# A change to a kernel

A Trainium2 kernel in raw Bass. Each change is traced through the code before it is run; then its result is given, and at the end why.

## The inputs

From the reference program:

~~~python
D_MODEL = 1024
BATCH = 1
SEQ = 1024
DEPTH = 2
DEC_BATCH = 1
DEC_SEQ = 64
PAST_LEN = 128
CHUNK = 64
D_CONV = D_MODEL
CONV_W = 3
RET_HEADS = 4
RET_DK = D_MODEL // 8
RET_DV = D_MODEL // 4
D_QK = RET_HEADS * RET_DK
D_RV = RET_HEADS * RET_DV
IN_SIZES = (D_CONV, D_CONV, D_CONV, D_CONV, D_QK, D_QK, D_RV, D_RV, D_MODEL, D_MODEL)
D_IN = sum(IN_SIZES)
ROPE_BASE = 10000.0
EPS = 1e-6
kernel_name = "gated_shortconv_retention_stream_step"
_drawn_inputs = setup_inputs
def setup_inputs(seed: int = 0) -> dict:
    key = jax.random.key(seed)
    ks = jax.random.split(key, 12)
    f32 = jnp.float32
    x_prompt = jax.random.normal(ks[0], (BATCH, SEQ, D_MODEL), f32)
    x_sample = jax.random.normal(ks[1], (DEC_BATCH, DEC_SEQ, D_MODEL), f32)
    state_conv = jax.random.normal(ks[2], (DEPTH, DEC_BATCH, CONV_W - 1, D_CONV), f32)
    state_ret = 0.5 * jax.random.normal(ks[3], (DEPTH, DEC_BATCH, RET_HEADS, RET_DK, RET_DV), f32)
    norm_g = 1.0 + 0.02 * jax.random.normal(ks[4], (DEPTH, D_MODEL), f32)
    w_in = jax.random.normal(ks[5], (DEPTH, D_MODEL, D_IN), f32) * D_MODEL ** -0.5
    conv_w = jax.random.normal(ks[6], (DEPTH, CONV_W, D_CONV), f32) * CONV_W ** -0.5
    w_a = jax.random.normal(ks[7], (DEPTH, D_CONV, D_MODEL), f32) * D_CONV ** -0.5
    w_r = jax.random.normal(ks[8], (DEPTH, D_RV, D_MODEL), f32) * D_RV ** -0.5
    w_o = jax.random.normal(ks[9], (DEPTH, D_MODEL, D_MODEL), f32) * D_MODEL ** -0.5
    final_g = 1.0 + 0.02 * jax.random.normal(ks[10], (D_MODEL,), f32)
    return {"x_prompt": x_prompt, "x_sample": x_sample, "state_conv": state_conv,
            "state_ret": state_ret, "norm_g": norm_g, "w_in": w_in, "conv_w": conv_w,
            "w_a": w_a, "w_r": w_r, "w_o": w_o, "final_g": final_g}
def setup_inputs(seed=0):
    import zlib
    import numpy as np
    out = dict(_drawn_inputs(seed))
    spreads = {}
    factors = {}
    for name, (base, spread) in spreads.items():
        noise = np.random.default_rng([zlib.crc32(name.encode()), seed]).standard_normal(out[name].shape)
        drawn = base * np.exp(spread * noise) if base else spread * noise
        out[name] = __import__('jax').numpy.asarray(drawn.astype(out[name].dtype))
    for name, factor in factors.items():
        out[name] = (out[name] * factor).astype(out[name].dtype)
    return out
~~~

## The kernel

This version passes the check below. Parts that the changes do not touch are left out, as marked.

~~~python
import concourse.bass as bass
from concourse import mybir
from contextlib import ExitStack
F32 = mybir.dt.float32
F32R = mybir.dt.float32r
BF16 = mybir.dt.bfloat16
ALU = mybir.AluOpType
ACT = mybir.ActivationFunctionType
P = 128
D = 1024
KT = D // P
SEQ, DEC, PAST = 1024, 64, 128
LAYERS = 2
HEADS, DK, DV = 4, 128, 256
CHUNK = 128
NCH = SEQ // CHUNK
SAMP = SEQ
TAIL = SAMP + DEC
COLS = TAIL
U_SAMP = SEQ + 2
BANK = 512
# ... lines 22 to 25 left out
EPS = 1e-6
Y_POOL = (2, 5)
Y_DVE = (0, 1, 3, 4, 6, 7, 8)
HC, B_, C_, ZA, Q_, K_, V_, ZR, GA, GR = 0, 1024, 2048, 3072, 4096, 4608, 5120, 6144, 7168, 8192
# ... lines 30 to 32 left out
NPAR = 96
NG = 4
PAIRS = [(kind, m) for m in range(KT) for kind in "AB"] + [(kind, h) for h in range(HEADS) for kind in "VZK"] \
    + [("G", m) for m in range(NG // 2, KT)]
NP = len(PAIRS)
U_G, U_A, U_R, U_O, NU = 0, NG, NG + 8, NG + 16, NG + 24
# ... lines 39 to 42 left out
def pair_columns(n):
    kind, m = PAIRS[n]
    return {"A": (HC + m * P, C_ + m * P), "B": (B_ + m * P, ZA + m * P), "V": (V_ + m * DV, V_ + m * DV + P),
# ... lines 46 to 74 left out
ACT_OUTS = [NG + sum(len(stores_of(i)) for i in range(n) if PAIRS[i][0] == "G") for n in range(NP + 1)]
def pair_count(l, n):
    return l * ((NP + 1 - n % 2) // 2) + n // 2 + 1
def build(nc, x_prompt, x_sample, state_conv, state_ret, norm_g, w_in, conv_w, w_a, w_r, w_o, final_g,
          rope_c, head_c, ident_c, y_prompt, y_sample, conv_p, ret_p, conv_s, ret_s, x_keep):
    with ExitStack() as ctx:
# ... lines 81 to 85 left out
        def place(name, shape, dtype, offset=None):
            n = 2 if dtype == BF16 else 4
            for s in shape[1:]:
                n *= s
            if offset is None:
                offset = at[0]
                at[0] += (n + 31) // 32 * 32
            return nc.alloc_sbuf_tensor_at(name, shape, dtype, offset=base + offset)
        TILE = COLS * 4
        QUAD = 4 * TILE
        QB12, QB11, QB21, QB22, QT = 0, QUAD, 2 * QUAD, 3 * QUAD, 4 * QUAD
        quad_at = {B11: QB11, B21: QB21, B22: QB22, T1_: QT, T2_: QT + QUAD, T3_: QT + 2 * QUAD, T4_: QT + 3 * QUAD, "B12": QB12}
        t_hi, t_lo, t_raw = {}, {}, {}
        for i, a in quad_at.items():
            t_hi[i] = place(f"t{i}_hi", [P, 4, HALF], F32R, offset=a)
            t_lo[i] = place(f"t{i}_lo", [P, 4, HALF], F32R, offset=a + QUAD // 2)
            if i in (T1_, T2_, T3_, T4_):
                t_raw[i] = place(f"t{i}_raw", [P, 4, HALF], F32, offset=a + QUAD // 2)
        at[0] = 8 * QUAD
        x_rows = place("x_rows", [P, NCH, D], F32, offset=QT)
        x = place("x", [P, KT, COLS], F32, offset=QT + 2 * QUAD)
        row_squares = place("row_squares", [P, NCH + 1, D], BF16, offset=QB12)
        x_end = place("x_end", [P, KT, COLS], F32, offset=0)
        y_rows = place("y_rows", [P, NCH + 1, D], F32, offset=KT * TILE)
        E = [place(f"e{b}", [P, COLS], F32, offset=QB12 + b * TILE) for b in range(4)]
        def split_tiles(name, places):
            return [(place(f"{name}_hi{k}", [P, COLS], F32R, offset=a), place(f"{name}_lo{k}", [P, COLS], F32R, offset=a + TILE),
                     place(f"{name}_raw{k}", [P, COLS], F32, offset=a + TILE)) for k, a in enumerate(places)]
        prod = split_tiles("prod", [QT + k * 2 * TILE for k in range(KT)])
        merged = split_tiles("m", [QT + k * 2 * TILE for k in range(KT)])
        raw_at = at[0]
        at[0] += 4 * P * KT * 4
        ring = at[0]
        at[0] += 7 * 4 * P * 4 * 2
        w_pair = [place(f"w_pair{b}", [P, 2, KT, P], F32, offset=raw_at + b * 2 * P * KT * 4) for b in range(2)]
        w_raw = [place(f"w_raw{s}", [P, D], F32, offset=raw_at + s * D * 4) for s in range(2)]
        s_hi = [place(f"s_hi{j}", [P, 4, P], F32R, offset=ring + j * 4096) for j in range(7)]
        s_lo = [place(f"s_lo{j}", [P, 4, P], F32R, offset=ring + j * 4096 + 2048) for j in range(7)]
        w_hi = [place(f"w_hi{s}", [P, D], F32R, offset=ring + s * 8192) for s in range(2)]
        w_lo = [place(f"w_lo{s}", [P, D], F32R, offset=ring + s * 8192 + 4096) for s in range(2)]
        u_at = at[0]
        U = place("U", [P, COLS + 8], F32)
        X0 = U[:, 2:2 + COLS]
        x1_t = place("X1", [P, COLS], F32)
        X1 = x1_t[:, :]
        XB = (X0, X1)
        par_rows = place("par_rows", [P, P], F32, offset=u_at + 64)
        snaps_at = at[0]
        snap = [place(f"snap{i}", [P, HALF], F32) for i in range(4)]
        acc = place("acc", [P, COLS], F32, offset=snaps_at)
        sq = place("sq", [P, COLS], F32, offset=snaps_at + TILE)
        xs = [[place(f"xs{b}{j}", [P, COLS], F32, offset=a + j * TILE) for j in range(2)]
              for b, a in enumerate((snaps_at, ring + 4 * 4096))]
        gate_in = [place(f"a_in{j}", [P, COLS], F32, offset=snaps_at + j * TILE) for j in range(2)]
        S_hi = place("S_hi", [P, NCH - 1, DV], F32R, offset=snaps_at)
        sums_at = at[0]
        sA = place("sA", [P, 4, P], F32)
        sB = place("sB", [P, 4, P], F32)
        hc = place("hc", [P, HEADS, NHC], F32, offset=sums_at)
        junk = [place(f"junk{c}", [P, DV], BF16, offset=sums_at + HEADS * NHC * 4 + c * 512) for c in range(4)]
        at[0] = max(at[0], sums_at + HEADS * NHC * 4 + 2048)
        rs_at = at[0]
        rs = place("rs", [P, COLS], F32)
        decayed = place("decayed", [P, NCH, CHUNK], F32, offset=rs_at)
        ident = place("ident", [P, P], F32)
        ones = place("ones", [P, P], F32)
        par = place("par", [P, NPAR], F32)
        conv_keep = place("conv_keep", [P, 2, 2, KT], F32)
        sums = place("sums", [P, 9], F32)
        means = place("means", [P, 9], F32)
# ... lines 156 to 160 left out
        I = ident[:, :]
# ... lines 162 to 166 left out
        z = [place(f"z{v}", [P, COLS], F32, offset=QB12 + v * TILE) for v in range(2)]
        K_lo = place("K_lo", [P, NCH, DK], F32R, offset=QB12 + 2 * TILE)
        Pr_hi = place("Pr_hi", [P, NCH, CHUNK], F32R, offset=QB12 + 2 * TILE + 4096)
        Pr = place("Pr", [P, NCH + 1, CHUNK], F32, offset=QB12 + 2 * TILE + 4096)
        V_lo = place("V_lo", [P, NCH, DV], F32R, offset=ring + 4 * 4096)
        Pr_lo = place("Pr_lo", [P, NCH, CHUNK], F32R, offset=ring + 6 * 4096)
# ... lines 173 to 177 left out
        V_hi = [place(f"V_hi{b}", [P, NCH, DV], F32R, offset=a) for b, a in enumerate((v0_at, v1_at))]
        V = [place(f"V{b}", [P, NCH + 1, DV], F32, offset=a) for b, a in enumerate((v0_at, v1_at))]
        K_hi = place("K_hi", [P, NCH, DK], F32R, offset=k_at)
        K = place("K", [P, NCH + 1, DK], F32, offset=k_at)
        S = place("S", [P, NCH + 2, DV], F32, offset=s_at)
        S_lo = place("S_lo", [P, NCH - 1, DV], F32R, offset=s_at)
        o = split_tiles("o", [QB22, QB11, QB22 + 2 * TILE, QB11 + 2 * TILE, QB12 + 2 * TILE, ring + 4 * 4096,
                              QB21, QB21 + 2 * TILE])
        a_out = X1
        ps = ctx.enter_context(nc.psum_tensor("ps", [P, 8, BANK], F32))
        psf = ps[:, :, :].rearrange("p b n -> p (b n)")
        def slot(s):
            return ps[:, 3 * s:3 * s + 3, 0:THIRD]
        def region(r):
            return ps[:, r:r + 2, 0:PART]
        def parts(a):
            return a.rearrange("p (c n) -> p c n", n=PART)
        def slot_pieces(s):
            return ((ps[:, 3 * s:3 * s + 2, 0:THIRD], lambda a: a[:, 0:2 * THIRD].rearrange("p (c n) -> p c n", c=2)),
                    (ps[:, 3 * s + 2, 0:LAST], lambda a: a[:, 2 * THIRD:COLS]))
# ... lines 198 to 204 left out
        k_s = ps[0:DEC, 5, 0:DK]
        v_s = ps[0:DEC, 5, DK:DK + DV]
        score_s = ps[0:DEC, 5, DK + DV:DK + DV + DEC]
        kv_s = ps[:, 5, 0:DV]
        out_s = ps[0:DEC, 5, DV:2 * DV]
        o_s = ps[:, 6, 0:2 * DEC].rearrange("p (v n) -> p v n", v=2)
        def sem(name):
            return ctx.enter_context(nc.semaphore(name))
        ident_loaded, consts_loaded, ones_set = sem("ident_loaded"), sem("consts_loaded"), sem("ones_set")
        rows_loaded = [sem(f"rows_loaded{c}") for c in range(NCH + 1)]
        set_once, act_table = sem("set_once"), sem("act_table")
        params_turned, params_ready = sem("params_turned"), sem("params_ready")
        rows_turned, rows_squared = sem("rows_turned"), sem("rows_squared")
        x_cols_act, x_cols_dve = sem("x_cols_act"), sem("x_cols_dve")
# ... lines 219 to 234 left out
        act_high, act_ready = sem("act_high"), sem("act_ready")
# ... lines 236 to 238 left out
        mean_ready, norm_power, diag_ready = sem("mean_ready"), sem("norm_power"), sem("diag_ready")
# ... lines 240 to 263 left out
        def chunk_cols(c):
            return (c * CHUNK, CHUNK) if c < NCH else (SAMP, DEC)
# ... lines 266 to 272 left out
        def _(sp):
# ... lines 274 to 276 left out
            sp.dma_start(x1_t[0:DEC, 0:D], x_sample[0]).then_inc(rows_loaded[NCH], 16)
# ... lines 278 to 287 left out
                sp.dma_start(w_raw[u % 2][:, :].rearrange("p (k n) -> p k n", k=KT), column_tile(w, l, col)).then_inc(raw_loaded[u % 2], 16)
            def prepared(l, n):
                g = l * NP + n
                sp.wait_ge(s_added, 4 * g + 4)
                sp.wait_ge(s_low_dve, 3 * g + 3)
            def load_pair(l, n):
                if n >= 2:
                    prepared(l, n - 2)
                elif n == 0:
                    sp.wait_ge(weights_split, l * NU + U_G + NG)
                for i, col in enumerate(pair_columns(n)):
                    sp.dma_start(w_pair[n % 2][:, i, :, :], column_tile(w_in, l, col)).then_inc(pair_loaded[n % 2], 16)
            def load_xs(l, k):
                b = 1 - k % 2
                if k >= 2:
                    sp.wait_ge(t_added, 4 * (4 * l + k - 1))
                for j in range(2):
                    sp.wait_ge(x_stored[k + 4 * j], 16 * (l + 1))
                    sp.dma_start(xs[b][j][:, :], x_keep[:, k + 4 * j, :]).then_inc(xs_loaded[b], 16)
            def store_pair(l, n):
                for i, (what, m, b) in enumerate(stores_of(n)):
                    if what in ("ga", "gr"):
                        sp.wait_ge(out_act, l * ACT_OUTS[NP] + ACT_OUTS[n] + i + 1)
                    else:
                        sp.wait_ge(out_dve, l * DVE_OUTS[NP] + DVE_OUTS[n] + i + 1)
                    sp.dma_start(kept[what][m], E[b][:, :]).then_inc(e_stored[b], 16)
            def load_kv(l, h):
                kept_there(sp, "k", l, h)
# ... lines 316 to 333 left out
            def gate_there(what, l, m):
                if m < NG // 2:
                    sp.wait_ge(g0_stored[what == "gr"], 16 * (NG // 2 * l + m + 1))
# ... lines 337 to 348 left out
            def load_merge(l, m):
                if m == 0:
                    sp.wait_ge(a_gated, l * KT + KT)
                elif m == 1:
# ... lines 353 to 363 left out
            def load_x(l, m):
                sp.wait_ge(x_stored[m], 16 * (l + 1))
                if l < LAYERS - 1:
                    if m < 2:
                        sp.wait_ge(merged_sum, l * KT + KT - 1 + m)
                    else:
                        sp.wait_ge(x_stored[m - 2], 16 * (l + 2))
                        sp.wait_ge(act_ready, (l + 1) * KT + m - 1)
# ... lines 372 to 384 left out
            for l in range(LAYERS):
# ... lines 386 to 393 left out
                for idx in range(2, NG):
# ... lines 395 to 400 left out
                for i in range(2, NG):
                    store_gate(l, i)
                for n in range(NP):
                    if n + 2 < NP:
                        load_pair(l, n + 2)
                    elif n + 2 == NP:
# ... lines 407 to 474 left out
                if l == LAYERS - 1:
# ... lines 476 to 479 left out
                    sp.dma_start(X1[:, 0:D], final_g.rearrange("(a n) -> a n", a=1).to_broadcast([P, D])).then_inc(g_loaded, 16)
# ... lines 481 to 483 left out
                for m in range(KT):
                    if m + 2 < KT:
                        load_unit(l, U_O + m + 2)
                    elif l < LAYERS - 1:
# ... lines 488 to 493 left out
            for c in (0, 1, 3, 4, 2, 6, 7, 5, 8):
# ... lines 495 to 500 left out
                else:
                    sp.dma_start(y_sample[0], y_rows[0:DEC, c, :]).then_inc(y_stored, 16)
# ... lines 503 to 506 left out
        def _(pool):
# ... lines 508 to 512 left out
            def split(l, idx):
# ... lines 514 to 518 left out
                elif u >= 2:
                    pool.wait_ge(unit_done, u - 1)
                tt(w_hi[s][:, :], w_raw[s][:, :], zero[:, 0:1].to_broadcast([P, D]), ALU.add).then_inc(weights_hi, 1)
                pool.wait_ge(weights_hi, u + 1)
                tt(w_lo[s][:, :], w_raw[s][:, :], w_hi[s][:, :].bitcast(F32), ALU.subtract).then_inc(weights_split, 1)
            def quadrant(l, n, i, k):
                return w_pair[n % 2][:, i, 4 * k:4 * k + 4, :]
            def low(l, n, j, src):
                g = l * NP + n
                pool.wait_ge(s_high, 7 * g + j + 1)
                tt(s_lo[j][:, :, :], src, s_hi[j][:, :, :].bitcast(F32), ALU.subtract).then_inc(s_low_pool, 1)
            def prepare_first(l, n):
# ... lines 531 to 536 left out
                tt(sA[:, :, :], quadrant(l, n, 1, 0), quadrant(l, n, 1, 1), ALU.add).then_inc(s_added, 1)
# ... lines 538 to 550 left out
            def norm_rstd(k):
                pool.wait_ge(mean_ready, k + 1)
                tt(power[:, :], means[:, :], neg_half[:, :], ALU.pow).then_inc(norm_power, 1)
            def o_pow(n, part, rows, c0, count):
                pool.wait_ge(o_mean, 3 * n + part + 1)
                tt(power[0:rows, c0:c0 + count], means[0:rows, c0:c0 + count],
                   neg_half[0:rows, c0:c0 + count], ALU.pow).then_inc(o_power, 1)
            for l in range(LAYERS):
# ... lines 559 to 565 left out
                for idx in range(2, NG):
# ... lines 567 to 572 left out
                for h in range(HEADS):
                    hn = l * HEADS + h
                    split(l, U_A + 2 * h + 2)
                    o_pow(hn, 0, DEC, 8, 1)
# ... lines 577 to 583 left out
            norm_rstd(LAYERS)
            pool.wait_ge(g_loaded, 16)
            for i, c in enumerate(Y_POOL):
                pool.wait_ge(y_scaled, i + 1)
                tt(y_rows[:, c, :], y_rows[:, c, :], X1[:, 0:D], ALU.mult).then_inc(y_gained, 1)
        @block.scalar
        def _(act):
            act.dma_start(par_rows[PG:PG + 16, :], norm_g.rearrange("l (k p) -> (l k) p", p=P)).then_inc(consts_loaded, 16)
            act.dma_start(par_rows[PW:PW + 48, :], conv_w.rearrange("l w (k p) -> (l w k) p", p=P)).then_inc(consts_loaded, 16)
            act.dma_start(par_rows[PS:PS + 32, :], state_conv.rearrange("l b r (k p) -> (l b r k) p", p=P)).then_inc(consts_loaded, 16)
# ... lines 594 to 610 stand in the diff
            def high_h(l, k, src):
                scale = par[:, PG + l * KT + k:PG + l * KT + k + 1]
                for half, i in enumerate((B11, "B12") if k < 4 else (B21, B22)):
                    do(t_hi[i][:, k % 4, :], src[:, half * HALF:(half + 1) * HALF], ACT.Copy, scale=scale).then_inc(act_high, 1)
            def copy_rstd(k):
                act.wait_ge(rstd_spread, k + 1)
                do(rs[:, 0:SEQ], psf[:, 4 * BANK:4 * BANK + SEQ], ACT.Copy).then_inc(rstd_copied, 1)
                do(rs[:, SEQ:COLS], ps[:, 7, 0:DEC], ACT.Copy).then_inc(rstd_copied, 1)
            def scale_xs(l, k):
                b = 1 - k % 2
                act.wait_ge(xs_loaded[b], 32 * (2 * l + k // 2 + 1))
                m = PG + l * KT + k
                do(xs[b][0][:, :], xs[b][0][:, :], ACT.Copy, scale=par[:, m:m + 1]).then_inc(xs_scaled, 1)
            def high_t(l, k):
                for i, order in ((T1_, 1), (T3_, 2), (T2_, 3), (T4_, 4)):
                    act.wait_ge(t_added, 16 * l + 4 * k + order)
                    do(t_hi[i][:, k, :], t_raw[i][:, k, :], ACT.Copy).then_inc(t_high, 1)
            def gate_first(l, i):
                act.wait_ge(g_scaled, 16 * l + i + 1)
                do(XB[i % 2], XB[i % 2], ACT.Sigmoid).then_inc(out_act, 1)
            def high_w(l, n, j):
                g = l * NP + n
                src = {M1: (0, 0), M2: (0, 1), M4: (1, 1)}.get(j)
                if n == 0:
                    if j < 4:
                        act.wait_ge(unit_done, l * NU + (U_G + NG - 1 if j < 2 else U_G + NG))
# ... lines 637 to 640 left out
                if src is not None:
                    act.wait_ge(pair_loaded[n % 2], 32 * pair_count(l, n))
                    a = w_pair[n % 2][:, src[0], 4 * src[1]:4 * src[1] + 4, :]
# ... lines 644 to 646 left out
                do(s_hi[j][:, :, :], a, ACT.Copy).then_inc(s_high, 1)
            def take(l, n, i):
# ... lines 649 to 654 left out
                do(parts(snap[i][:, :]), region((0, 4, 0, 0)[i]), ACT.Copy).then_inc(snapped, 1)
            def swap(l, n, j):
# ... lines 657 to 659 left out
                do(E[2 + j][0:64, :], E[j][64:128, :], ACT.Copy).then_inc(swapped, 1)
                do(E[2 + j][64:128, :], E[j][0:64, :], ACT.Copy).then_inc(swapped, 1)
            def finish(l, n):
                kind, m = PAIRS[n]
                t = l * KT + m
                if kind == "A":
                    act.wait_ge(u_ready, t + 1)
                    own = par[:, PW + l * 24 + 16 + m:PW + l * 24 + 16 + m + 1]
                    do(X1[:, 0:SEQ], U[:, 2:2 + SEQ], ACT.Identity, scale=own)
                    do(X1[:, SAMP:TAIL], U[:, 2 + U_SAMP:2 + U_SAMP + DEC], ACT.Identity, scale=own).then_inc(conv_first, 1)
                elif kind == "B":
                    act.wait_ge(za_scaled, t + 1)
                    do(E[1][:, :], E[3][:, :], ACT.Sigmoid).then_inc(za_gate, 1)
                elif kind == "Z":
                    for j in range(2):
                        act.wait_ge(z_scaled, 2 * (l * HEADS + m) + j + 1)
                        do(XB[1 - j], E[2 + j][:, :], ACT.Sigmoid).then_inc(z_gate, 1)
                elif kind == "K":
                    swap(l, n, 1)
                elif kind == "G":
                    for j, b in enumerate(pair_buffers(n)):
                        act.wait_ge(g_scaled, 16 * l + 2 * m + j + 1)
                        do(E[b][:, :], E[b][:, :], ACT.Sigmoid).then_inc(out_act, 1)
            def high_prod(l, k):
                act.wait_ge(prod_loaded[k], 16 * (l + 1))
                do(prod[k][0][:, :], prod[k][2][:, :], ACT.Copy).then_inc(prod_high, 1)
            def take_a(l, m):
# ... lines 687 to 692 left out
                for psum, cols in slot_pieces(0):
                    i = do(cols(a_out), psum, ACT.Copy)
                i.then_inc(a_taken, 1)
            def squares(n, part, rows, c0, srcs):
                act.wait_ge(o_squared, 3 * n + part)
                for j, src in enumerate(srcs):
                    i = do(junk[j][0:rows, :], src, ACT.Square, accum_out=sums[0:rows, c0 + j:c0 + j + 1])
                i.then_inc(o_squared, 1)
            def high_q(l, h):
                act.wait_ge(q_loaded, 16 * (l * HEADS + h + 1))
                act.wait_ge(b_done, (l * HEADS + h) * NB)
                do(q_hi[:, :], qT[:, 0:SEQ], ACT.Copy).then_inc(q_high, 1)
            def high_state(hn, part):
                a, b = ((0, 3), (3, NCH - 1))[part]
                act.wait_ge(scanned, hn * NCH + b + 1)
                do(S_hi[:, a:b, :], S[:, a:b, :], ACT.Copy).then_inc(s_state_high, 1)
            def high_o(l, k):
                act.wait_ge(o_loaded[k], 16 * (l + 1))
                do(o[k][0][:, :], o[k][2][:, :], ACT.Copy).then_inc(o_high, 1)
            def high_m(l, m):
                act.wait_ge(merged_sum, l * KT + m + 1)
                do(merged[m][0][:, :], gate_in[m % 2][:, :], ACT.Copy).then_inc(m_high, 1)
            for l in range(LAYERS):
# ... lines 716 to 723 stand in the diff
                high_t(l, 1)
                gate_first(l, 1)
                scale_xs(l, 2)
                high_t(l, 2)
                scale_xs(l, 3)
                high_t(l, 3)
                high_w(l, 0, M1)
                high_w(l, 0, M2)
                for i in range(2, NG - 1):
                    gate_first(l, i)
                for j in (M5, M6, M3, M7, M4):
                    high_w(l, 0, j)
                for i in range(max(2, NG - 1), NG):
# ... lines 737 to 768 left out
                for h in range(HEADS):
# ... lines 770 to 775 left out
                    do(K_hi[:, :, :], by_chunk(sm_a), ACT.Identity, scale=hc[:, h, KDEC:KDEC + 1]).then_inc(k_high, 1)
# ... lines 777 to 780 left out
                    do(V_hi[h % 2][:, :, 0:P], by_chunk(sm_a), ACT.Copy).then_inc(v_high, 1)
# ... lines 782 to 787 left out
                    do(Pr_hi[:, :, :], decayed[:, :, :], ACT.Copy).then_inc(pr_high, 1)
                    act.wait_ge(b_done, hn * NB + S_V1 + 1)
                    do(V_hi[h % 2][:, :, P:DV], by_chunk(sm_b), ACT.Copy).then_inc(v_high, 1)
                    act.wait_ge(c_done, hn * NC_ + C_X + 1)
                    do(K[0:DEC, NCH, :], k_s, ACT.Identity, scale=hc[0:DEC, h, KDECS:KDECS + 1])
                    do(V[h % 2][0:DEC, NCH, :], v_s, ACT.Copy).then_inc(sample_copied, 1)
# ... lines 794 to 796 left out
                    squares(hn, 0, DEC, 8, [out_s])
# ... lines 798 to 808 left out
                for v in range(2):
                    do(o[6 + v][0][:, :], z[v][:, :], ACT.Copy).then_inc(o_high, 1)
                for m in range(KT):
                    high_m(l, m)
                for m in range(KT):
                    act.wait_ge(o_taken, l * KT + m + 1)
                    src = XB[m % 2] if l < LAYERS - 1 else x_end[:, m, :]
                    if l < LAYERS - 1:
                        high_h(l + 1, m, src)
                    if m == 0:
                        act.wait_ge(m_ready, l * KT + KT)
                        do(acc[:, :], src, ACT.Square).then_inc(squared, 1)
                    elif m < KT - 1:
                        act.wait_ge(ssq_added, l * (KT - 1) + m - 1)
                        do(sq[:, :], src, ACT.Square).then_inc(squared, 1)
            act.wait_ge(norm_power, LAYERS + 1)
            for c in Y_POOL:
                act.wait_ge(y_turned, c + 1)
                a = 2 * BANK * (c % 3)
                do(y_rows[:, c, :], psf[:, a:a + D], ACT.Copy, scale=power[:, c:c + 1]).then_inc(y_scaled, 1)
        @block.vector
        def _(dve):
            V_ = nc.vector
            tt, stt = V_.tensor_tensor, V_.scalar_tensor_tensor
            wrote = [0]
            def done(i):
                i.then_inc(dve_wrote, 1)
                wrote[0] += 1
                return wrote[0]
            def after(n):
                dve.wait_ge(dve_wrote, n)
            V_.memset(means[:, :], 1.0).then_inc(set_once, 1)
            for c in (1, 3, 5, 7, NCH):
                dve.wait_ge(rows_turned, c + 1)
# ... lines 843 to 852 stand in the diff
            dve.wait_ge(x_cols_dve, 5)
            def low_h(l, k, src):
                scale = par[:, PG + l * KT + k:PG + l * KT + k + 1]
                for half, i in enumerate((B11, "B12") if k < 4 else (B21, B22)):
                    dve.wait_ge(act_high, 2 * (l * KT + k) + half + 1)
                    r = stt(t_lo[i][:, k % 4, :], src[:, half * HALF:(half + 1) * HALF], scale,
                            t_hi[i][:, k % 4, :].bitcast(F32), ALU.mult, ALU.subtract)
                r.then_inc(act_ready, 1)
            def norm_means(l):
                dve.wait_ge(norm_summed, l + 1)
                V_.tensor_scalar(means[:, 0:NCH], ps[:, 3, 0:NCH], 1.0 / D, EPS, ALU.mult, ALU.add)
                d = done(V_.tensor_scalar(means[0:DEC, 8:9], ps[0:DEC, 3, 8:9], 1.0 / D, EPS, ALU.mult, ALU.add))
                after(d)
                stt(means[:, 0:NCH], ps[:, 3, 16:16 + NCH], 1.0 / D, means[:, 0:NCH], ALU.mult, ALU.add)
                stt(means[0:DEC, 8:9], ps[0:DEC, 3, 24:25], 1.0 / D, means[0:DEC, 8:9], ALU.mult, ALU.add).then_inc(mean_ready, 1)
            def norm_diag(k):
                dve.wait_ge(norm_power, k + 1)
                if k:
                    dve.wait_ge(x_stored[KT - 2], 16 * (k + 1))
                tt(X0[:, 0:SEQ].rearrange("p (c n) -> p c n", n=P), I[:, None, :].to_broadcast([P, NCH, P]),
                   power[:, 0:NCH, None].to_broadcast([P, NCH, P]), ALU.mult)
                V_.tensor_scalar(X0[0:DEC, SAMP:TAIL], I[0:DEC, 0:DEC], power[0:DEC, 8:9], None, ALU.mult).then_inc(diag_ready, 1)
            def combine_t(l, k):
                a, b = xs[1 - k % 2]
                gain = par[:, PG + l * KT + k + 4:PG + l * KT + k + 5]
                dve.wait_ge(xs_scaled, 4 * l + k + 1)
                t1, t2, t3, t4 = (t_raw[i][:, k, :] for i in (T1_, T2_, T3_, T4_))
                b11, b12, x21, x22 = a[:, 0:HALF], a[:, HALF:COLS], b[:, 0:HALF], b[:, HALF:COLS]
                tt(t1, b12, b11, ALU.subtract).then_inc(t_added, 1)
                stt(t3, x22, gain, b12, ALU.mult, ALU.subtract).then_inc(t_added, 1)
                dve.wait_ge(t_added, 16 * l + 4 * k + 1)
                stt(t2, x22, gain, t1, ALU.mult, ALU.subtract).then_inc(t_added, 1)
                dve.wait_ge(t_added, 16 * l + 4 * k + 3)
                stt(t4, x21, gain, t2, ALU.mult, ALU.subtract).then_inc(t_added, 1)
            def low_t(l, k):
                dve.wait_ge(t_added, 16 * l + 4 * k + 4)
                for order, i in enumerate((T1_, T3_, T2_, T4_)):
                    dve.wait_ge(t_high, 16 * l + 4 * k + order + 1)
                    r = tt(t_lo[i][:, k, :], t_raw[i][:, k, :], t_hi[i][:, k, :].bitcast(F32), ALU.subtract)
                r.then_inc(t_ready, 1)
            def gate_first(l, i):
# ... lines 894 to 896 left out
                if i >= 2:
                    dve.wait_ge(g0_stored[j], 16 * (NG // 2 * l + i // 2))
                elif j == 1 and l:
                    dve.wait_ge(x_stored[KT - 1], 16 * (l + 1))
                b0, b3 = G_BANKS[j][0], G_BANKS[j][3]
                tt(parts(XB[j][:, 0:3 * PART]), ps[:, b0:b0 + 3, 0:PART], parts(rs[:, 0:3 * PART]), ALU.mult)
                i = tt(XB[j][:, 3 * PART:COLS], ps[:, b3, 0:PART], rs[:, 3 * PART:COLS], ALU.mult)
                i.then_inc(g_scaled, 1)
            def low_w(l, n, j):
                g = l * NP + n
                dve.wait_ge(s_high, 7 * g + j + 1)
                src = w_pair[n % 2][:, 1, 4:8, :] if j == M4 else (sA if j == M3 else sB)[:, :, :]
                tt(s_lo[j][:, :, :], src, s_hi[j][:, :, :].bitcast(F32), ALU.subtract).then_inc(s_low_dve, 1)
            def combine(l, n, q):
# ... lines 911 to 918 left out
                tt(parts(out), psum, kept_part, ALU.add).then_inc(combined, 1)
            def tap(w, back):
                for out, u, n in ((0, 2, SEQ), (SAMP, 2 + U_SAMP, DEC)):
                    i = stt(X1[:, out:out + n], U[:, u - back:u - back + n], par[:, w:w + 1], X1[:, out:out + n], ALU.mult, ALU.add)
                return i
            def conv_input(l, n):
# ... lines 925 to 929 left out
                if m == 0:
                    for j in range(2):
                        dve.wait_ge(g0_stored[j], 16 * NG // 2 * (l + 1))
                    dve.wait_ge(conv_stored, 64 * l)
                    dve.wait_ge(set_once, 2)
                after(d)
                tt(U[:, 2:2 + SEQ], E[0][:, 0:SEQ], E[1][:, 0:SEQ], ALU.mult)
                d = done(tt(U[:, 2 + U_SAMP:2 + U_SAMP + DEC], E[0][:, SAMP:TAIL], E[1][:, SAMP:TAIL], ALU.mult))
                after(d)
                V_.tensor_copy(conv_keep[:, 0, :, m], U[:, SEQ:2 + SEQ])
                V_.tensor_copy(conv_keep[:, 1, :, m], U[:, U_SAMP + DEC:2 + U_SAMP + DEC]).then_inc(conv_kept, 1)
                s = PS + l * 16 + m
                V_.tensor_copy(U[:, 2 + SEQ:3 + SEQ], par[:, s:s + 1])
                V_.tensor_copy(U[:, 3 + SEQ:4 + SEQ], par[:, s + 8:s + 9]).then_inc(u_ready, 1)
# ... lines 944 to 950 left out
            def finish(l, n):
# ... lines 952 to 962 left out
                elif kind == "V":
                    for b in range(2):
                        tt(E[b][:, :], E[b][:, :], rs[:, :], ALU.mult).then_inc(out_dve, 1)
                elif kind == "Z":
# ... lines 967 to 972 left out
                elif kind == "K":
# ... lines 974 to 977 left out
                    for j in range(2):
# ... lines 979 to 983 left out
                        tt(E[2 + j][:, :], E[j][:, :], E[2 + j][:, :], ALU.add).then_inc(out_dve, 1)
                elif kind == "G":
# ... lines 986 to 995 left out
            def mean(hn, part, rows, c0, count):
                h = hn % HEADS
                dve.wait_ge(o_squared, 3 * hn + part + 1)
                V_.tensor_scalar(means[0:rows, c0:c0 + count], sums[0:rows, c0:c0 + count], hc[0:rows, h, OA_:OA_ + 1],
                                 EPS, ALU.mult, ALU.add).then_inc(o_mean, 1)
            def normalise(hn, part, rows, c0, count, src):
                h = hn % HEADS
                dve.wait_ge(o_power, 3 * hn + part + 1)
                d = done(V_.tensor_scalar(rstds[0:rows, c0:c0 + count], power[0:rows, c0:c0 + count], hc[0:rows, h, OB_:OB_ + 1],
                                          None, ALU.mult))
                after(d)
                i = tt(V[h % 2][0:rows, c0:c0 + count, :], src, rstds[0:rows, c0:c0 + count, None].to_broadcast([rows, count, DV]), ALU.mult)
                i.then_inc((c_free, a_free, b_free)[part], 1)
# ... lines 1009 to 1019 left out
            def scan(l, h, c):
                small = by_value((sm_a, sm_b)[c // 4])
                if c == 0:
                    i = V_.tensor_copy(S[:, 0, :], small[:, 0, :])
                else:
                    i = stt(S[:, c, :], S[:, c - 1, :], hc[:, h, G128:G128 + 1], small[:, c % 4, :], ALU.mult, ALU.add)
                return i
            def low_state(hn, part):
                a, b = ((0, 3), (3, NCH - 1))[part]
                dve.wait_ge(s_state_high, 2 * hn + part + 1)
                tt(S_lo[:, a:b, :], S[:, a:b, :], S_hi[:, a:b, :].bitcast(F32), ALU.subtract).then_inc(s_state_split, 1)
            def low_o(l, k, src):
                dve.wait_ge(o_high, l * KT + k + 1)
                tt(o[k][1][:, :], src, o[k][0][:, :].bitcast(F32), ALU.subtract).then_inc(o_ready, 1)
            for l in range(LAYERS):
# ... lines 1035 to 1049 stand in the diff
                for i in range(2, NG):
                    gate_first(l, i)
                for j in (M3, M7, M4):
                    low_w(l, 0, j)
                for n in range(NP):
                    more = n + 1 < NP
                    if n and PAIRS[n - 1][0] == "A":
                        conv_input(l, n - 1)
                        combine(l, n, 0)
                        taps_done[0] = conv_taps(l, n - 1)
                    else:
# ... lines 1061 to 1073 left out
                for h in range(HEADS):
# ... lines 1075 to 1104 left out
                    tt(Pr[0:DEC, NCH, 0:DEC], score_s, hc[0:DEC, h, MASK:MASK + DEC], ALU.mult).then_inc(c_free, 1)
# ... lines 1106 to 1120 left out
                    stt(S[:, NCH, :], S[:, NCH + 1, :], hc[:, h, G64:G64 + 1], kv_s, ALU.mult, ALU.add).then_inc(sample_state, 1)
                    mean(hn, 0, DEC, 8, 1)
                    normalise(hn, 0, DEC, 8, 1, out_s[:, None, :])
# ... lines 1124 to 1136 left out
                for m in range(KT):
# ... lines 1138 to 1144 left out
                    tt(gate_in[m % 2][:, :], gate_in[m % 2][:, :], XB[m % 2], ALU.add).then_inc(merged_sum, 1)
                    dve.wait_ge(m_high, l * KT + m + 1)
                    tt(merged[m][1][:, :], gate_in[m % 2][:, :], merged[m][0][:, :].bitcast(F32), ALU.subtract).then_inc(m_ready, 1)
                for m in range(KT):
# ... lines 1149 to 1151 left out
                    for psum, cols in slot_pieces(m % 2):
                        i = tt(cols(xm), psum, cols(xm), ALU.add)
# ... lines 1154 to 1161 left out
                    if 0 < m < KT - 1:
# ... lines 1163 to 1165 left out
                        tt(acc[:, :], acc[:, :], sq[:, :], ALU.add).then_inc(ssq_added, 1)
                norm_means(l)
            dve.wait_ge(norm_power, LAYERS + 1)
            dve.wait_ge(g_loaded, 16)
            for c in Y_DVE:
                dve.wait_ge(y_turned, c + 1)
                n = P if c < NCH else DEC
                a = 2 * BANK * (c % 3)
                stt(y_rows[0:n, c, :], psf[0:n, a:a + D], power[0:n, c:c + 1], X1[0:n, 0:D], ALU.mult, ALU.mult).then_inc(y_read, 1)
        @block.tensor
# ... lines 1176 to 1181 stand in the diff
                    pe.wait_ge((x_cols_act, x_cols_dve)[c % 2], c // 2)
                _, n = chunk_cols(c)
                src = x_rows[:, c, :] if c < NCH else X1[0:DEC, 0:D]
                for k in range(KT):
# ... lines 1186 to 1193 stand in the diff
                pe.wait_ge(o_taken, KT * (l + 1))
                for t, squares in enumerate((acc, sq)):
                    pe.wait_ge(ssq_added, l * (KT - 1) + KT - 2 + t)
                    for c in range(NCH + 1):
                        a, n = chunk_cols(c)
                        i = mm(ps[0:n, 3, 16 * t + c:16 * t + c + 1], squares[:, a:a + n], ones[:, 0:1], start=True, stop=True)
                i.then_inc(norm_summed, 1)
            def norm_spread(l):
                pe.wait_ge(diag_ready, l + 1)
                for c in range(NCH):
                    mm(psf[:, 4 * BANK + c * P:4 * BANK + (c + 1) * P], ones[:, :], X0[:, c * P:(c + 1) * P], start=True, stop=True)
                mm(ps[:, 7, 0:DEC], ones[0:DEC, :], X0[0:DEC, SAMP:TAIL], start=True, stop=True).then_inc(rstd_spread, 1)
            def gate_unit(l, i_):
                j, u = i_ % 2, l * NU + U_G + i_
                pe.wait_ge(weights_split, u + 1)
                if i_ == 0 and l:
                    pe.wait_ge(o_taken, KT * (l - 1) + KT - 1)
                if i_ == 1:
                    pe.wait_ge(rstd_copied, 2 * (l + 1))
                if i_ >= 2:
# ... lines 1214 to 1224 stand in the diff
                                   src[:, k % 4, (blk % 2) * PART:(blk % 2 + 1) * PART],
                                   start=(k == 0 and t == 0), stop=(k == KT - 1 and t == 2))
                i.then_inc(unit_done, 1)
            def product(l, n, j):
                r, operand = REGION[j], (B11, B21, T1_, T2_, B22, T3_, T4_)[j]
                for k in range(4):
                    for t, (s, b) in enumerate(((s_hi, t_hi), (s_hi, t_lo), (s_lo, t_hi))):
                        for p in range(2):
                            i = mm(ps[:, r + p, 0:PART], s[j][:, k, :], b[operand][:, k, p * PART:(p + 1) * PART],
                                   start=(FRESH[j] and k == 0 and t == 0), stop=(k == 3 and t == 2),
                                   skip_group_check=True)
                i.then_inc(product_done, 1)
            def pair(l, n):
                g = l * NP + n
                if n == 0:
                    pe.wait_ge(g_scaled, 16 * l + NG - 1)
# ... lines 1241 to 1245 left out
                if n == 0:
                    pe.wait_ge(g_scaled, 16 * l + NG)
# ... lines 1248 to 1265 left out
            def row_tile(u, slot_, k, tiles):
                hi, lo = tiles[k][0], tiles[k][1]
                for t, (w, b) in enumerate(((w_hi, hi), (w_hi, lo), (w_lo, hi))):
                    for c, cn in enumerate((THIRD, THIRD, LAST)):
                        i = mm(ps[:, 3 * slot_ + c, 0:cn], w[u % 2][:, k * P:(k + 1) * P], b[:, c * THIRD:c * THIRD + cn],
# ... lines 1271 to 1277 left out
            def turn_keys(l, h):
# ... lines 1279 to 1283 left out
                for c in range(NCH):
                    i = turn(by_chunk(sm_a)[:, c, :], kT[:, c * CHUNK:(c + 1) * CHUNK], I)
                i.then_inc(a_done, 1)
            def turn_values(l, h, v):
# ... lines 1288 to 1293 left out
                for c in range(NCH):
                    i = turn(out[:, c, :], vT[v][:, c * CHUNK:(c + 1) * CHUNK], I)
# ... lines 1296 to 1304 left out
            def sample_batch(l, h):
                pe.wait_ge(c_free, 2 * (l * HEADS + h))
                mm(score_s, kT[:, SAMP:TAIL], qT[:, SAMP:TAIL], start=True, stop=True)
                turn(k_s, kT[:, SAMP:TAIL], I)
                for v in range(2):
                    i = turn(v_s[:, v * P:(v + 1) * P], vT[v][:, SAMP:TAIL], I)
# ... lines 1311 to 1319 left out
            def sample_output(l, h):
# ... lines 1321 to 1323 left out
                mm(kv_s, K[0:DEC, NCH, :], V[h % 2][0:DEC, NCH, :], start=True, stop=True)
                mm(out_s, Pr[0:DEC, NCH, 0:DEC], V[h % 2][0:DEC, NCH, :], start=True, stop=False)
# ... lines 1326 to 1341 left out
            def turn_output_sample(hn):
                pe.wait_ge(b_free, 5 * hn + 2)
                pe.wait_ge(a_free, 3 * hn + 3)
                pe.wait_ge(c_free, 2 * hn + 2)
                for v in range(2):
                    i = mm(o_s[:, v, :], V[hn % 2][0:DEC, NCH, v * P:(v + 1) * P], I[0:DEC, 0:DEC], start=True, stop=True)
                i.then_inc(b_done, 1)
            def turn_output(hn, v):
                pe.wait_ge(b_free, 5 * hn + 3 + v)
                for c in range(NCH):
                    i = turn(by_chunk(sm_b)[:, c, :], V[hn % 2][:, c, v * P:(v + 1) * P], I)
# ... lines 1353 to 1361 stand in the diff
                for h in range(HEADS):
                    hn = l * HEADS + h
                    for step in range(2 * KT):
                        m, k = 2 * h + step // KT, step % KT
                        u = l * NU + U_A + m
                        if step == 0:
                            turn_keys(l, h)
                        elif step == 3:
                            turn_values(l, h, 0)
                        elif step == 5 and h:
                            turn_output_sample(hn - 1)
                            turn_output(hn - 1, 0)
                        elif step == 7 and h:
                            turn_output(hn - 1, 1)
                        elif step == 8:
                            scores(l, h)
                        elif step == 9:
                            turn_values(l, h, 1)
                            sample_batch(l, h)
                        elif step == 11:
                            keys_by_values(l, h, 0)
                        elif step == 12:
                            keys_by_values(l, h, 1)
                        elif step == 14:
                            sample_output(l, h)
                        elif step == 15:
# ... lines 1388 to 1434 left out
            pe.wait_ge(mean_ready, LAYERS + 1)
            for c in range(NCH + 1):
                if c - 3 in Y_POOL:
                    pe.wait_ge(y_scaled, Y_POOL.index(c - 3) + 1)
                elif c >= 3:
                    pe.wait_ge(y_read, Y_DVE.index(c - 3) + 1)
                a, n = chunk_cols(c)
                for k in range(KT):
                    o_ = 2 * BANK * (c % 3) + k * P
                    i = turn(psf[0:n, o_:o_ + P], x_end[:, k, a:a + n], I)
                i.then_inc(y_turned, 1)
_INS = ["x_prompt", "x_sample", "state_conv", "state_ret", "norm_g", "w_in", "conv_w", "w_a", "w_r", "w_o", "final_g"]
_OUTS = [(1, SEQ, D), (1, DEC, D), (LAYERS, 1, 2, D), (LAYERS, 1, HEADS, DK, DV),
         (LAYERS, 1, 2, D), (LAYERS, 1, HEADS, DK, DV)]
def shape_constants(np):
# ... lines 1450 to 1452 left out
    pos[SAMP:TAIL] = PAST + np.arange(DEC)
# ... lines 1454 to 1461 left out
    for h in range(HEADS):
# ... lines 1463 to 1465 left out
        heads[h, 0:DEC, KDECS] = g ** (DEC - 1 - i[0:DEC])
# ... lines 1467 to 1469 left out
        heads[h, :, G64] = g ** DEC
    return {"rope_c": rope, "head_c": heads, "ident_c": np.eye(P, dtype=np.float32)}
def kernel(**inputs):
# ... lines 1473 to 1485 left out
    for i, shape in enumerate(_OUTS):
# ... lines 1487 to 1491 left out
~~~

## The check

Each version is built for the chip and then run in the instruction-level simulator with its race detector on. The run must end, and the outputs must be finite and agree with the reference within bounds. A version can fail by a data race, a semaphore race, a deadlock, NaN or inf, wrong values, a read of memory that it has not written, or a refusal by the build. The simulator fills memory that was never written with NaN and refuses most reads of bytes that still belong to an earlier tile.

## Change 1, to the kernel above

~~~diff
--- before.py
+++ after.py
@@ -594,17 +594,19 @@
             act.wait_ge(ones_set, 3)
             do = nc.scalar.activation
             do(junk[3][:, 0:1], zero[:, :], ACT.Sigmoid).then_inc(act_table, 1)
-            for c in range(NCH + 1):
+            act.wait_ge(params_turned, 1)
+            do(par[:, :], ps[:, 6, 0:NPAR], ACT.Copy).then_inc(params_ready, 1)
+            def square_rows(c):
                 act.wait_ge(rows_loaded[c], 16)
                 _, n = chunk_cols(c)
                 src = x_rows[:, c, :] if c < NCH else X1[0:DEC, 0:D]
                 do(row_squares[0:n, c, :], src, ACT.Square, accum_out=sums[0:n, c:c + 1]).then_inc(rows_squared, 1)
-                if c % 2 == 0 and c < NCH:
+            for c in range(NCH - 1):
+                square_rows(c)
+                if c % 2 == 0:
                     act.wait_ge(rows_turned, c + 1)
                     a, n = chunk_cols(c)
                     do(x[:, :, a:a + n], psf[:, 0:KT * n].rearrange("p (k n) -> p k n", k=KT), ACT.Copy).then_inc(x_cols_act, 1)
-            act.wait_ge(params_turned, 1)
-            do(par[:, :], ps[:, 6, 0:NPAR], ACT.Copy).then_inc(params_ready, 1)
             act.wait_ge(params_ready, 1)
             act.wait_ge(x_cols_act, 4)
             act.wait_ge(x_cols_dve, 5)
@@ -716,8 +718,13 @@
                 if l == 0:
                     for k in range(KT):
                         high_h(0, k, x[:, k, :])
+                        if k in (1, 3):
+                            square_rows(NCH - 1 + k // 2)
+                else:
+                    scale_xs(l, 0)
                 copy_rstd(l)
-                scale_xs(l, 0)
+                if l == 0:
+                    scale_xs(l, 0)
                 scale_xs(l, 1)
                 high_t(l, 0)
                 gate_first(l, 0)
@@ -843,10 +850,11 @@
                 a, n = chunk_cols(c)
                 b = 3 * BANK * (c % 2)
                 V_.tensor_copy(x[:, :, a:a + n], psf[:, b:b + KT * n].rearrange("p (k n) -> p k n", k=KT)).then_inc(x_cols_dve, 1)
-            dve.wait_ge(rows_squared, NCH + 1)
-            dve.wait_ge(set_once, 1)
-            V_.tensor_scalar(means[:, 0:NCH], sums[:, 0:NCH], 1.0 / D, EPS, ALU.mult, ALU.add)
-            V_.tensor_scalar(means[0:DEC, 8:9], sums[0:DEC, 8:9], 1.0 / D, EPS, ALU.mult, ALU.add).then_inc(mean_ready, 1)
+            def row_means():
+                dve.wait_ge(rows_squared, NCH + 1)
+                dve.wait_ge(set_once, 1)
+                V_.tensor_scalar(means[:, 0:NCH], sums[:, 0:NCH], 1.0 / D, EPS, ALU.mult, ALU.add)
+                V_.tensor_scalar(means[0:DEC, 8:9], sums[0:DEC, 8:9], 1.0 / D, EPS, ALU.mult, ALU.add).then_inc(mean_ready, 1)
             dve.wait_ge(params_ready, 1)
             V_.memset(U[:, 0:2], 0.0).then_inc(set_once, 1)
             dve.wait_ge(x_cols_act, 4)
@@ -1035,15 +1043,21 @@
                 if l == 0:
                     for k in range(KT):
                         low_h(0, k, x[:, k, :])
-                norm_diag(l)
-                if l == 0:
+                        if k == 2:
+                            row_means()
+                        elif k == 4:
+                            norm_diag(0)
                     for k in range(KT):
                         dve.wait_ge(x_stored[k], 16)
                     dve.wait_ge(act_ready, KT)
+                    combine_t(l, 0)
                 else:
                     dve.wait_ge(unit_done, l * NU)
+                    combine_t(l, 0)
+                    norm_diag(l)
                 for k in range(4):
-                    combine_t(l, k)
+                    if k:
+                        combine_t(l, k)
                     low_t(l, k)
                     if k < 2:
                         gate_first(l, k)
@@ -1176,6 +1190,8 @@
         def _(pe):
             mm, turn = nc.tensor.matmul, nc.tensor.transpose
             pe.wait_ge(ident_loaded, 16)
+            pe.wait_ge(consts_loaded, 48)
+            turn(ps[:, 6, 0:NPAR], par_rows[0:NPAR, :], I[0:NPAR, 0:NPAR]).then_inc(params_turned, 1)
             for c in range(NCH + 1):
                 pe.wait_ge(rows_loaded[c], 16)
                 if c >= 2:
@@ -1186,8 +1202,6 @@
                     a = 3 * BANK * (c % 2) + k * n
                     i = turn(psf[:, a:a + n], src[:, k * P:(k + 1) * P], I[0:n, 0:n])
                 i.then_inc(rows_turned, 1)
-            pe.wait_ge(consts_loaded, 48)
-            turn(ps[:, 6, 0:NPAR], par_rows[0:NPAR, :], I[0:NPAR, 0:NPAR]).then_inc(params_turned, 1)
             pe.wait_ge(ones_set, 3)
             pe.wait_ge(params_ready, 1)
             def norm_sums(l):
@@ -1214,11 +1228,15 @@
                     pe.wait_ge(g_scaled, 16 * l + i_ - 1)
                 for k in range(KT):
                     if i_ == 0:
-                        pe.wait_ge(act_ready, l * KT + k + 1)
+                        pe.wait_ge(act_high, 2 * (l * KT + k + 1))
                     if i_ == 0 and l and k == 3:
                         norm_sums(l - 1)
+                    if i_ == 0 and k == (7 if l else 6):
+                        norm_spread(l)
                     left, right = (B11, "B12") if k < 4 else (B21, B22)
-                    for t, (w, part) in enumerate(((w_hi, t_hi), (w_hi, t_lo), (w_lo, t_hi))):
+                    for t, (w, part) in enumerate(((w_hi, t_hi), (w_lo, t_hi), (w_hi, t_lo))):
+                        if i_ == 0 and t == 2:
+                            pe.wait_ge(act_ready, l * KT + k + 1)
                         for blk in range(4):
                             src = part[(left, right)[blk // 2]]
                             i = mm(ps[:, G_BANKS[j][blk], 0:PART], w[u % 2][:, k * P:(k + 1) * P],
@@ -1353,9 +1371,7 @@
                 i.then_inc(b_done, 1)
             for l in range(LAYERS):
                 last = l * NP + NP - 1
-                gate_unit(l, 0)
-                norm_spread(l)
-                for i_ in range(1, NG):
+                for i_ in range(NG):
                     gate_unit(l, i_)
                 for n in range(NP):
                     pair(l, n)
~~~

### Trace

1. Hunks in the diff's order.
 - ACT preamble: the `par` copy from `ps[:, 6, 0:NPAR]` moves ahead of the rows. `square_rows(c)` becomes a function, and the preamble loop covers c = 0..6 only.
 - ACT layer 0: `square_rows(7)` follows `high_h(0, 1)` and `square_rows(8)` follows `high_h(0, 3)`. In layer 1 `scale_xs(1, 0)` precedes `copy_rstd`.
 - DVE preamble: the row means become `row_means()`.
 - DVE layer: `row_means` after `low_h(0, 2)`, `norm_diag(0)` after `low_h(0, 4)`; in layer 1 `combine_t(1, 0)` precedes `norm_diag(1)`.
 - PE preamble: the parameter transpose into bank 6 moves before the row transposes.
 - PE `gate_unit`: waits on `act_high`, then `act_ready` before t = 2; the order of the three products changes; `norm_spread` sits at k = 6 (layer 0) or 7 (layer 1).
 - PE layer loop: a plain loop over `gate_unit`.

2. Parameters first. PE waits `consts_loaded` 48 and writes bank 6; ACT waits `params_turned` 1 and writes `par`. The row transposes start at `3 * BANK * (c % 2)` and span 1024 columns, so they use banks 0, 1 and 3, 4. Bank 6 is not among them. For `consts_loaded` PE waits only on three ACT-queue DMAs issued before these ACT waits. ACT's other early wait, `ones_set` 3, comes before both versions. `par_rows` lies at `u_at + 64`, under `U`; `norm_diag` writes `X0` only after DVE's `params_ready` wait, which follows the transpose. This move closes.

3. Preamble loop. c = 0, 2, 4, 6 give four `x_cols_act` increments, matching `act.wait_ge(x_cols_act, 4)`. c = 0..6 give seven `rows_squared`; c = 7 (k = 1: 8 - 1 + 0) and c = 8 (k = 3: 8 - 1 + 1) give nine, which is what `row_means` awaits. The counts agree.

4. Can the new waits form a cycle? DVE does `low_h` 0, 1, 2, then waits for `rows_squared` 9. That needs ACT to pass `high_h(0, 3)`; `high_h` contains no wait, and `rows_loaded` comes from DMAs. Then `norm_diag(0)` after k = 4 waits `norm_power` 1, which Pool raises on `mean_ready` 1. PE's first five trips need `act_ready` up to 5 and k = 5 needs 6, given by `low_h(0, 5)` after `norm_diag`. At k = 6 `norm_spread(0)` needs `diag_ready` 1, already on its way. No cycle. In layer 1 `combine_t(1, 0)` needs `xs_scaled` 5, raised before `copy_rstd(1)`, so `norm_diag(1)` is not blocked by ACT waiting for `rstd_spread`.

5. Do the late squares write bytes now in use by the split operands? `row_squares` is `[P, NCH + 1, D]` in BF16 at `QB12` = 0, so slot c spans bytes 2048c to 2048c + 2048. `TILE` = 1088 * 4 = 4352 and `QUAD` = 17408. `t_hi["B12"]` starts at 0, `t_lo["B12"]` at 8704, `t_hi[B11]` at 17408. HALF's definition is left out, but `b[:, HALF:COLS]` paired with `[0:HALF]` and the half-quad of 8704 = 4 * 544 * 4 fix it at 544, so one k slice is 2176 bytes.

6. Slot 7 is bytes 14336 to 16384. `t_lo["B12"]` slices: k = 0 at 8704, k = 1 at 10880, k = 2 at 13056 to 15232, k = 3 at 15232 to 17408. Slot 7 meets k = 2 and 3. DVE writes the k = 2 slice in `low_h(0, 2)` after `dve.wait_ge(act_high, 6)`, the increment of an ACT instruction queued behind `square_rows(7)`. ACT is a strict FIFO in the Trainium skill's TensorE page, so the square's write is ahead of that signal. Slot 7 is placed where it does no harm.

7. Slot 8 is bytes 16384 to 18432 on partitions 0 to 63. Does anything live there when it is written? It crosses two slices. Bytes 16384 to 17408 are the tail of `t_lo["B12"][:, 3, :]`, which DVE writes in `low_h(0, 3)` after `act_high` reaches 2 * 3 + 1 + 1 = 8. That eighth increment is made by `high_h(0, 3)`, issued before `square_rows(8)`. Nothing makes DVE wait for `rows_squared` 9 at that point... except `row_means()`, which DVE calls at k == 2, before `low_h(0, 3)`, and which waits `rows_squared` 9. So this half is ordered: the square lands before DVE's k = 3 write.

8. Bytes 17408 to 18432 are the first 256 fp32 columns of `t_hi[B11][:, 0, :]` (17408 to 19584). `high_h(0, 0)` wrote this slice with `t_hi[i][:, k % 4, :]`, i = B11, half 0, several ACT instructions before `square_rows(8)`. In the earlier version all nine squares, and the `par` copy behind them, preceded ACT's `params_ready` wait, and `high_h(0, 0)` came after that wait, so the overlap was harmless. Now the square overwrites live data on partitions 0 to 63.

9. Who reads the slice, and is that ordered with the square? DVE's `low_h(0, 0)` reads it after `act_high` 1; nothing makes `square_rows(8)` wait for that read, since its only wait is `rows_loaded[8]`. PE's `gate_unit(0, 0)` at k = 0 reads it for t = 0 and t = 1 after `act_high` 2, and ACT has no wait on PE either. Units 1 to 3 and `product` with operand B11 read it later and get squares in place of the split input. So the write is unordered with earlier readers on two engines on every schedule, whatever the actual timing.

10. Would values come first? The corrupted bytes are pairs of finite bf16 squares read as fp32, finite too, so the consequence on a chip would be wrong values. The unordered access happens at the beginning of layer 0, well before any output is compared.

11. The remaining places: the reordered t loop keeps `start=(k == 0 and t == 0)` and `stop` at t = 2, and t = 2 awaits `act_ready` for `t_lo`; the middle product reads `w_lo`, covered by `weights_split`. `G_BANKS` is defined in left-out lines, so whether banks 4, 5 and 7 of `norm_spread` clash with unit 0's banks rests there.

12. Weighing: the `square_rows(8)` write over `t_hi[B11][:, 0, :]` is certain in address and has no ordering wait. It corrupts data as well, but the forecast is that the race detector reports the unordered ACT write against the DVE or PE read first, with wrong values as the second possibility.

Verdict before the run: it fails with a data race (chance of passing: 4 in 100).

### Result

The version failed with a data race.

~~~text
RaceCondition: Single-core race (core 0)
WRITE(row_squares_71) without proper synchronization with prior op WRITE(t0_hi_49) which is Activation instruction #17, but this WRITE is only synchronized with Activation instructions through #16.
Prior Instruction I-3000 : ACT Activation wait:S[x_cols_dve]>=5 out=[dt.float32r@t0_hi_49_set:[[2176, 128], [1, 544]]] in=[dt.float32@x_70_set:[[8704, 128], [1, 544]], 0, dt.float32@par_175_set:[[96, 128], [1, 1]], 0] func=ActivationFunctionType.Copy  update:S[act_high]++1
Current Instruction I-3011 : ACT Activation wait:S[rows_loaded8]>=16 out=[dt.bfloat16@row_squares_71_set+8192:[[9216, 64], [1, 1024]], dt.float32@sums_177_set+8:[[9, 64], [1, 1]]] in=[dt.float32@X1_149_set:[[1088, 64], [1, 1024]], 0, 1, 0] func=ActivationFunctionType.Square  update:S[rows_squared]++1
~~~

## Trying a fix

Step 8 found it. I-3011 writes `row_squares` slot 8 (`+8192` bf16 elements, 16384 bytes) across `t0_hi`, which I-3000 wrote. The late square needs another scratch. The unused 2048 bytes after `x_rows` suit it, keeping its late issue without extra waits.

~~~diff
--- before.py
+++ after.py
@@ -106,4 +106,5 @@
         x = place("x", [P, KT, COLS], F32, offset=QT + 2 * QUAD)
         row_squares = place("row_squares", [P, NCH + 1, D], BF16, offset=QB12)
+        sample_squares = place("sample_squares", [P, D], BF16, offset=QT + NCH * D * 4)
         x_end = place("x_end", [P, KT, COLS], F32, offset=0)
         y_rows = place("y_rows", [P, NCH + 1, D], F32, offset=KT * TILE)
@@ -601,5 +602,6 @@
                 _, n = chunk_cols(c)
                 src = x_rows[:, c, :] if c < NCH else X1[0:DEC, 0:D]
-                do(row_squares[0:n, c, :], src, ACT.Square, accum_out=sums[0:n, c:c + 1]).then_inc(rows_squared, 1)
+                squares_out = row_squares[0:n, c, :] if c < NCH else sample_squares[0:n, :]
+                do(squares_out, src, ACT.Square, accum_out=sums[0:n, c:c + 1]).then_inc(rows_squared, 1)
             for c in range(NCH - 1):
                 square_rows(c)
~~~

`x_rows` ends at QT + 32768 and `x` starts at QT + 34816, so the 2048-byte scratch fits exactly. Its bytes are next used by the T2 slice at k = 3, after DVE has waited for `rows_squared` 9. Slot 7 stays ordered by `act_high`. No count changes. The remaining risk is a second fault in the moved waits, the layer 1 reordering or the unseen `G_BANKS`; these look sound, so a pass is likely. Chance of passing: 84 in 100.

The patched version passed the check.

The run confirms the new place: change 1 with the ninth square in `sample_squares` passes in the simulator; it was not run on a chip. The patch cures the fault, adds no wait and gives up no part of the change, only 2048 bytes that the printed places leave free until T2's k = 3 slice. `square_rows(7)` keeps its slot. No run tested the moved waits or the `norm_spread` hunk alone.

## Why change 1 failed

The rule, from the message, is that a later place in the ACT queue did not by itself order the two overlapping writes.

In the passing kernel the same bytes overlapped, but all nine squares came before `act.wait_ge(params_ready, 1)`, whose `par` copy followed them, and `high_h(0, 0)` came after that wait.

On a chip (not run) the code gives harm: `square_rows(8)` destroys the B11 high half that PE's later gate units and `product` still read.

The trace in hindsight. Steps 7 and 8 decided it; both recount correctly. Step 12 is false in "against the DVE or PE read first": the message names ACT's own earlier write to `t0_hi`. Step 9 looked only for DVE and PE readers and never tested that ACT write; the unordered readers it names follow from the code but are not reported. Step 6 cleared slot 7, and the patched version leaves that slot in place and passes, which agrees with it in the simulator. Step 11 rested on the left-out `G_BANKS`. The patched version keeps `norm_spread` in its new place, which settles that doubt for the simulator only.

To carry over. When a scratch write is moved later on its engine, add up the bytes of its every slot against the tiles written in between, and test the same engine's earlier writes as well as other engines' reads and writes. Ask also whether the bytes are still read later: a wait between the two writes would order them and still leave the squares over the B11 slice.
